# A change to a kernel

A Trainium2 kernel in raw Bass. Each change is traced through the code before it is run; then its result is given, and at the end why.

## The inputs

From the reference program:

~~~python
D_MODEL = 1024
BATCH = 1
SEQ = 512
DEPTH = 1
DEC_BATCH = 8
DEC_SEQ = 4
PAST_LEN = 512
PAGE_SIZE = 128
MIX_WIDTH = D_MODEL
HG_HEADS = 4
HG_DIM = (MIX_WIDTH // 2) // HG_HEADS
HG_WIDTH = HG_HEADS * HG_DIM
HG_CHUNK = 32
MB_HEADS = 8
MB_DIM = (MIX_WIDTH - HG_WIDTH) // MB_HEADS
MB_WIDTH = MB_HEADS * MB_DIM
MB_BLOCK = 256
MB_TOPK = 3
MB_QBLK = 64
IN_WIDTHS = (HG_WIDTH, HG_WIDTH, HG_WIDTH, HG_WIDTH, MB_WIDTH, MB_WIDTH, MB_WIDTH)
IN_PROJ = sum(IN_WIDTHS)
MEM_LEN = 256
XA_HEADS = 4
XA_DIM = D_MODEL // XA_HEADS
N_GROUPS = 4
EXP_PER_GROUP = 8
N_EXPERTS = N_GROUPS * EXP_PER_GROUP
EXP_TOPK = 2
D_EXPERT = D_MODEL
MOE_BLK = 128
RMS_EPS = 1e-6
kernel_name = 'hymba_hgrn2_moba_hmoe_step'
~~~

The reference program's inputs, by name, type and shape:

~~~text
x_prompt: float32 [1, 512, 1024]
x_sample: float32 [8, 4, 1024]
state_hgrn: float32 [1, 8, 4, 128, 128]
cache_moba_k: float32 [1, 40, 128, 8, 64]
cache_moba_v: float32 [1, 40, 128, 8, 64]
cache_mem_k: float32 [1, 8, 256, 4, 256]
cache_mem_v: float32 [1, 8, 256, 4, 256]
page_table: int32 [8, 4]
mem_prompt: float32 [1, 256, 1024]
g_mix: float32 [1, 1024]
w_in: float32 [1, 1024, 3584]
hg_lb: float32 [2, 512]
hg_norm: float32 [1, 128]
w_out: float32 [1, 1024, 1024]
g_cross: float32 [1, 1024]
g_mem: float32 [1, 1024]
w_xq: float32 [1, 1024, 1024]
w_xk: float32 [1, 1024, 1024]
w_xv: float32 [1, 1024, 1024]
w_xo: float32 [1, 1024, 1024]
g_ffn: float32 [1, 1024]
w_grp: float32 [1, 1024, 4]
b_grp: float32 [1, 4]
w_exp: float32 [1, 1024, 32]
b_exp: float32 [1, 32]
w1: float32 [1, 32, 1024, 1024]
w3: float32 [1, 32, 1024, 1024]
w2: float32 [1, 32, 1024, 1024]
g_final: float32 [1024]
~~~

## The kernel

This version passes the check below. Parts that the changes do not touch are left out, as marked.

~~~python
from contextlib import ExitStack
import numpy as np
import concourse.bass as bass
from concourse import mybir
F32 = mybir.dt.float32
U32 = mybir.dt.uint32
I32 = mybir.dt.int32
ACT = mybir.ActivationFunctionType
ALU = mybir.AluOpType
AX = mybir.AxisListType.X
P = 128
D = 1024
KC = D // P
SEQ = 512
NT = SEQ // P
NB, NQ = 8, 4
NS = NB * NQ
TOK = SEQ + NS
TILES = [(i, P) for i in range(NT)] + [(NT, NS)]
HG, HD = 4, 128
CH, SUB = 32, 8
NCH = SEQ // CH
MB, MD = 8, 64
PAGE, NPG, NPHYS = 128, 4, 40
PAST = NPG * PAGE
XH, XD, MEM = 4, 256, 256
MT = MEM // P
NG, EPG = 4, 8
# ... lines 29 to 34 stand in the diff
def constants():
    p = np.arange(P)
    c = {}
    c["c_ident"] = np.eye(P)
    t = np.arange(SEQ)
    tt = t % P
    c["c_maskd"] = ((p[:, None] // SUB == tt[None] // SUB) & (p[:, None] <= tt[None]))
    off = np.zeros((P, 3, SEQ // CH, SUB))
    for j in range(1, CH // SUB):
        for ch in range(NCH):
            s0 = (ch % (P // CH)) * CH
            off[s0:s0 + j * SUB, j - 1, ch, :] = 1
    c["c_masko"] = off.reshape(P, 3 * SEQ // CH * SUB)
    r = np.arange(NS)
    ms = (r[:, None] // NQ == r[None] // NQ) & (r[:, None] <= r[None])
    c["c_masks"] = np.tile(ms, (1, HG))
    c["c_bsel"] = (r[:, None] // NQ == np.arange(NB)[None])
    scan = np.ones(TOK)
    scan[0:SEQ:CH] = 0
    scan[SEQ::NQ] = 0
    c["c_scan"] = np.broadcast_to(scan, (P, TOK))
    x = np.arange(SEQ + SEQ - P)[None] - p[:, None] - (SEQ - P)
    c["c_alibi"] = np.where(x <= 0, x, NEG)
    b, h, q = p // 32, (p % 32) // NQ, p % NQ
    slope = 2.0 ** (-(h + 1.0))
    sb = np.full((P, PAST + 2 * NS), NEG)
    sb[:, :PAST] = -slope[:, None] * (PAST + q[:, None] - np.arange(PAST)[None])
    for g in range(2):
        for k in range(NS):
            ok = (k // NQ == 4 * g + b) & (k % NQ <= q)
            sb[:, PAST + NS * g + k] = np.where(ok, -slope * (q - k % NQ), NEG)
    c["c_sbias"] = sb
# ... lines 67 to 73 stand in the diff
        ("mk_prompt", (1, 1, SEQ, MB, MD)), ("mv_prompt", (1, 1, SEQ, MB, MD)),
        ("xk_prompt", (1, 1, MEM, XH, XD)), ("xv_prompt", (1, 1, MEM, XH, XD)),
        ("hg_sample", (1, NB, HG, HD, HD)), ("mk_sample", (1, NB, NQ, MB, MD)),
        ("mv_sample", (1, NB, NQ, MB, MD))]
IN = {"hq": 0, "hf": 1, "hi": 2, "hg": 3, "mq": 4, "mk": 5, "mv": 6}
WBLOCKS = [("w_in", IN[n], n) for n in ("mk", "hf", "hq", "mq", "mv", "hg", "hi")] + \
          [("w_xk", 0, "xk0"), ("w_xk", 1, "xk1"), ("w_xv", 0, "xv0"), ("w_xv", 1, "xv1"),
           ("w_out", 0, "o0"), ("w_out", 1, "o1"), ("w_xq", 0, "xq0"), ("w_xq", 1, "xq1"),
           ("w_xo", 0, "xo0"), ("w_xo", 1, "xo1")]
WPOS = {n: i for i, (_, _, n) in enumerate(WBLOCKS)}
LAST_HALF = [NT] + list(range(NT))
RING = 6
def plan_jobs():
    jobs = []
    def add(eng, *name):
        jobs.append((name, eng))
    def turned(what, tiles):
        for i, _ in tiles:
            add("A", what, i, 0)
            add("V", what, i, 1)
    def all_of(eng, what, numbers=range(5)):
# ... lines 95 to 213 left out
    add("V", "table")
    return jobs
class Banks:
    def __init__(self, nc, psum, sem):
        self.psum = psum
# ... lines 219 to 228 left out
    def bank(self, *name):
        return self.psum[self.number[name] % RING]
# ... lines 231 to 245 left out
        self.sem, self.n = sem, 0
# ... lines 247 to 252 left out
def step_kernel(nc, a):
    with ExitStack() as ctx:
        def sb(name, shape, dt=F32):
            return ctx.enter_context(nc.sbuf_tensor(name, shape, dt))
        def sem(name):
            return ctx.enter_context(nc.semaphore(name))
# ... lines 259 to 261 left out
        r_mix = sb("r_mix", [P, KC * TOK])
# ... lines 263 to 265 left out
        maskd = sb("maskd", [P, SEQ])
        masko = sb("masko", [P, 3 * P])
        masks = sb("masks", [NS, HG * NS])
        bsel = sb("bsel", [NS, NB])
        scan = sb("scan", [P, TOK])
        alibi = sb("alibi", [P, 2 * SEQ - P])
        sbias = sb("sbias", [P, PAST + 2 * NS])
        mvs = sb("mvs", [NS, 512])
        srows = sb("srows", [P, P])
        before = sb("before", [P, P])
        ones = sb("ones", [P, P])
        iota = sb("iota", [P, P])
        tokid = sb("tokid", [P, 5])
        steps = sb("steps", [P, 8])
        lbl = sb("lbl", [P, 2, HG])
        lb = sb("lb", [P, HG])
        omlb = sb("omlb", [P, HG])
        ghn = sb("ghn", [P, HD])
        ss = sb("ss", [P, 22])
        y0 = sb("y0", [P, 22])
        nt = sb("nt", [P, 4, 22])
        hss = sb("hss", [P, 5, HG])
        hy0 = sb("hy0", [P, 5, HG])
        hnt = nt[:, :, 0:5 * HG].rearrange("p k (i h) -> p k i h", h=HG)
# ... lines 290 to 295 stand in the diff
        gates = sb("gates", [P, 2, 5])
        psum_t = ctx.enter_context(nc.psum_tensor("psum", [P, 8, 512], F32))
        psum = [psum_t[:, n, :] for n in range(8)]
        tok_rows = nc.dram_tensor("tok_rows", [TOK, D], F32, kind="Internal").ap()
        out_rows = nc.dram_tensor("out_rows", [NBLK * CAP, D], F32, kind="Internal").ap()
        def part(buf, at, *shape):
            n = int(np.prod(shape))
            v = buf[:, at:at + n]
            if len(shape) == 1:
                return v
            names = "abcd"[:len(shape)]
            kw = {c: s for c, s in zip(names[1:], shape[1:])}
            return v.rearrange(f"p ({' '.join(names)}) -> p {' '.join(names)}", **kw)
        flat = ring[:, :, :, :].rearrange("p a b n -> p (a b n)")
        W0, KV, TAIL = 0, 8192, 16384
        wslot = [part(flat, W0 + 4096 * n, KC, 512) for n in range(2)]
        xr = part(r_x, 0, 5, D)
        hT = part(r_h, 0, KC, TOK)
        mixT = part(r_mix, 0, KC, TOK)
        hn = [part(r_c, D * n, D) for n in range(2)]
        qh = part(r_c, 0, HG, TOK)
# ... lines 317 to 370 left out
        for name, n in (("lg", 5 * 36), ("g8", 40), ("m8", 40), ("i8f", 5), ("ohg", 20), ("ge", 20), ("gw", 5),
                        ("pr", 5 * 32), ("se", 40), ("me", 40), ("ek", 10), ("ex", 5), ("eid", 10),
                        ("m", 2 * 5 * 32), ("ms", 5 * 32), ("cnt", 32), ("big", 32 * 8), ("ovn", 32),
                        ("ove", 32), ("ovs", 32), ("tmp", 2 * 5 * 32), ("rk", 10), ("qk", 10), ("rr", 10),
                        ("ovk", 10), ("sk", 10), ("t1", 10), ("t2", 10), ("ohs", 2 * 5 * NBLK),
                        ("ohr", 2 * 5 * CAP), ("cmp", XBLK * 32), ("exs", XBLK), ("bias", 36), ("wr", KC * 36)):
# ... lines 377 to 379 left out
        i8 = sb("i8", [P, 5, 8], U32)
        xg = part(r_c, 0, D)
# ... lines 382 to 385 left out
        ys = [part(r_c, 6144 + 512 * n, 512) for n in range(2)]
# ... lines 387 to 389 left out
        J = Banks(nc, psum, sem)
# ... lines 391 to 395 left out
        mem_in = sem("mem_in")
        s0_in = sem("s0_in")
        k_in = [sem(f"k{n}_in") for n in range(3)]
        v_in = sem("v_in")
        xk_in = [sem(f"xk{n}_in") for n in range(3)]
        xv_in = sem("xv_in")
        xr_in = sem("xr_in")
        rtw_in = sem("router_weights_in")
        rooted = sem("rooted")
        normed = sem("normed")
        exped = sem("exped")
        hgd, hga = sem("hg_exponents"), sem("hg_exps")
        zeroed = sem("zeroed")
        head_ready = sem("head_ready")
        o_gated, o_root, heads_done = sem("o_gated"), sem("o_root"), sem("heads_done")
        qkx_done = sem("qx_and_kdx_done")
        s_max, s_exp, s_share, s_prob = sem("s_max"), sem("s_exp"), sem("s_share"), sem("s_prob")
        qx_done = sem("qx_done")
        sc_full, sc_free = sem("sample_scores_full"), sem("sample_scores_free")
        ss_max, ss_exp, ss_prob = sem("ss_max"), sem("ss_exp"), sem("ss_prob")
        xs_max, xs_exp, xs_prob = sem("xs_max"), sem("xs_exp"), sem("xs_prob")
# ... lines 417 to 422 stand in the diff
        a_step, v_step, p_step = sem("act_step"), sem("dve_step"), sem("pool_step")
        wm_in = [sem(f"moe_w{r}_in") for r in range(12)]
        wm_odd_in = [sem(f"moe_odd_w{r}_in") for r in range(4)]
        up_used, down_used = sem("moe_up_weights_used"), sem("moe_down_weights_used")
        xg_in = sem("xg_in")
        xt_full, xt_free = sem("xt_full"), sem("xt_free")
        up_exp, up_free = sem("up_exp"), sem("up_free")
        ht_full, ht_free = sem("ht_full"), sem("ht_free")
        y_free = sem("y_free")
        dve_moe = sem("dve_moe_steps")
        rows_in = [sem(f"out_rows{n}_in") for n in range(2)]
        moe_done, late_stored = sem("moe_done"), sem("late_stored")
        yg_in = [sem(f"yg{n}_in") for n in range(5)]
        fin_out = sem("fin_out")
        block = ctx.enter_context(nc.Block())
        CONSTS = [(ident, "c_ident"), (maskd, "c_maskd"), (masko, "c_masko"), (masks, "c_masks"),
                  (bsel, "c_bsel"), (scan, "c_scan"), (alibi, "c_alibi"), (sbias, "c_sbias"),
                  (before, "c_before"), (ones, "c_ones"), (iota, "c_iota"), (tokid, "c_tokid"),
                  (steps, "c_steps")]
        NCONST = 16 * (len(CONSTS) - 1 + 2)
        x_rows = a["x_prompt"].rearrange("b (i p) d -> p (b i) d", p=P)
# ... lines 444 to 465 left out
        def reused(j, c):
            return not isinstance(j, int) or 2 * j + c >= 2
# ... lines 468 to 470 left out
        def load_pages(eng, pages, dst, pool_name, b, s):
            for j in range(NPG):
                src = a[pool_name][0][bass.ds(pages[b][j], 1)].rearrange("a r h d -> (a r) (h d)")
                eng.dma_start(dst[:, j, :], src).then_inc(s, 16)
        @block.sync
        def _(sp):
            for i in range(NT):
                sp.dma_start(xr[:, i, :], x_rows[:, i, :]).then_inc(x_in[i], 16)
                if i == 0:
                    sp.dma_start(gain[:, :], a["g_mix"].to_broadcast([P, D])).then_inc(gain0_in, 16)
# ... lines 481 to 533 left out
            sp.wait_ge(xg_in, 16)
# ... lines 535 to 562 left out
            n_ov = sp.value_load(ovi[0:1, 0:1], min_val=0, max_val=XBLK)
            with sp.If(n_ov > 0):
                with sp.Fori(0, XBLK // 2) as j:
                    with sp.If(2 * j < n_ov):
                        for u in range(2):
                            ex = sp.value_load(ovi[0:1, bass.ds(2 * j + (u + 1), 1)], min_val=0, max_val=NE - 1)
# ... lines 569 to 571 left out
            for i, r in TILES:
                sp.wait_ge(normed, 18 + i)
                sp.dma_start(y_rows[:, i, :] if i < NT else y_samp, yg[i][0][0:r, :]).then_inc(fin_out, 16)
            sp.wait_ge(fin_out, 80)
        @block.gpsimd
        def _(pool):
            for n, (buf, name) in enumerate(CONSTS):
                if n == 1:
                    pool.wait_ge(x_in[NT], 16)
                full = buf[:, :] if len(buf.shape) == 2 else buf[:, :, :].rearrange("p a b -> p (a b)")
                q = ident_in if name == "c_ident" else const_in
                pool.dma_start(full, a[name]).then_inc(q, 16)
            pool.dma_start(lbl[:, :, :], a["hg_lb"].rearrange("l (h k) -> k l h", k=HD),
                           allow_slow_non_contiguous=True).then_inc(const_in, 16)
            pool.dma_start(ghn[:, :], a["hg_norm"].to_broadcast([P, HD])).then_inc(const_in, 16)
            pool.memset(zeros[:, :], 0.0).then_inc(p_step, 1)
            pool.wait_ge(p_step, 1)
            n = XBLK * CAP * D // P // P
            pool.dma_start(out_rows[NE * CAP:, :].rearrange("(p r) (c d) -> p (r c) d", p=P, d=P),
                           zeros[:, :].unsqueeze(1).to_broadcast([P, n, P])).then_inc(zeros_out, 16)
            pool.wait_ge(normed, 5)
# ... lines 593 to 598 stand in the diff
            pool.dma_start(s0, a["state_hgrn"][0].rearrange("b h k v -> k b h v")).then_inc(s0_in, 16)
            pool.dma_start(gain[:, :], a["g_mem"].to_broadcast([P, D])).then_inc(gain_in, 16)
            J.wait_emptied(pool, "Us", NB - 1)
            pool.dma_start(a["hg_sample"][0].rearrange("b h k v -> k b h v"), s0).then_inc(out_s0, 16)
            pool.wait_ge(normed, 7)
            pool.dma_start(gain[:, :], a["g_cross"].to_broadcast([P, D])).then_inc(gain_in, 16)
            J.wait_filled(pool, "KT", NB - 1, 3)
            pool.dma_start(xr[:, 0:NT, :], x_rows).then_inc(xr_in, 16)
            pool.dma_start(xr[0:NS, NT, :], x_samp).then_inc(xr_in, 16)
            J.wait_filled(pool, "mem", 3, 1)
            pool.wait_ge(out_mem, 32)
            for b in range(NB):
                if b == 2:
                    pool.wait_ge(normed, 12)
                    pool.dma_start(gain[:, :], a["g_ffn"].to_broadcast([P, D])).then_inc(gain_in, 16)
                    J.wait_filled(pool, "XOT", XH - 1, 1)
                if b >= 3:
                    J.wait_filled(pool, "XKT", b - 3, 3)
                pool.dma_start(xkbuf[b % 3], a["cache_mem_k"][0][b].rearrange("(m p) h d -> p m (h d)", p=P))\
                    .then_inc(xk_in[b % 3], 16)
            J.wait_filled(pool, "XOsT", 1, 1)
            wr = rt["wr"].rearrange("p (k n) -> p k n", k=KC)
            pool.dma_start(wr[:, :, 0:NG], a["w_grp"][0].rearrange("(k p) n -> p k n", p=P)).then_inc(rtw_in, 16)
# ... lines 622 to 627 stand in the diff
            pool.wait_ge(rows_out[0], 48)
            pool.wait_ge(rows_out[1], 32)
# ... lines 630 to 646 stand in the diff
                                            bass.IndirectOffsetOnAxis(ap=yidx[0:r, k, i:i + 1], axis=0))\
                        .then_inc(yg_in[i], 16)
        @block.scalar
        def _(act):
            st = Steps(a_step)
            def rstd_root(n, src, width, out_junk):
                r = src.shape[0]
                st.did(act.activation(out_junk, src, ACT.Square, accum_out=ss[0:r, n:n + 1]))
                st.settle(act)
                act.activation(y0[0:r, n:n + 1], ss[0:r, n:n + 1], ACT.Sqrt, scale=1.0 / width, bias=EPS)\
                    .then_inc(rooted, 1)
            def norm_root(n, src):
                r = src.shape[0]
                rstd_root(n, src, D, hn[n % 2][0:r, :])
            def evac(out, *name, view=None):
                J.wait_filled(act, *name)
                src = J.bank(*name)
                J.empties(act.activation(out, view(src) if view else src, ACT.Copy), *name)
            def sample_rows(*what):
                evac(srows[:, :], *what, "rows", view=lambda s: s[:, 0:P])
            def turned(what, i):
                evac(hT[:, 0:4, tok(i)], what, i, 0,
                     view=lambda s: s.rearrange("p (k t) -> p k t", k=4)[:, :, 0:rows(i)])
            def rows_evac(dst, what, i):
# ... lines 671 to 674 left out
                for n in range(4):
                    ins = act.activation(dst[0:NS, P * n:P * (n + 1)], J.bank(what, i)[NS * n:NS * (n + 1), 0:P], ACT.Copy)
# ... lines 677 to 728 left out
            for c in range(5):
                J.wait_filled(act, "mq", c)
                s = J.bank("mq", c)
                if c < 4:
                    ins = act.activation(mqT[:, c, 0:SEQ], s, ACT.Copy, scale=MD ** -0.5)
                else:
                    ins = act.activation(mqT[:, :, SEQ:TOK], s[:, 0:128].rearrange("p (c t) -> p c t", c=4),
                                         ACT.Copy, scale=MD ** -0.5)
# ... lines 737 to 792 left out
            def probs(n):
# ... lines 794 to 796 left out
                act.activation(p, p, ACT.Copy, scale=stat[:, 3, n % 8:n % 8 + 1]).then_inc(s_prob, 1)
# ... lines 798 to 894 left out
            def scaled_q(half, c):
                J.wait_filled(act, "xq", half, c)
                s = J.bank("xq", half, c)
                if c < 4:
                    ins = act.activation(qT[:, 4 * half + c, 0:SEQ], s, ACT.Copy, scale=XD ** -0.5)
                else:
                    ins = act.activation(qT[:, 4 * half:4 * half + 4, SEQ:TOK],
                                         s[:, 0:128].rearrange("p (c t) -> p c t", c=4), ACT.Copy, scale=XD ** -0.5)
# ... lines 903 to 928 left out
            def mem_exps(g):
                act.wait_ge(xs_max, 2 * XH + g + 1)
                act.activation(xsx, psum[6][:, 0:MEM], ACT.Exp, bias=stat[:, 1, 0:1], accum_out=stat[:, 2, 0:1])\
# ... lines 932 to 952 left out
            def stored_and_turned(n):
                i = LAST_HALF[n]
                act.wait_ge(normed, 13 + n)
                act.dma_start(tok_rows[P * i:P * i + rows(i), :], hn[n % 2][0:rows(i), :]).then_inc(rows_out[n % 2], 16)
                turned("h3T", i)
            for n, i in enumerate(LAST_HALF):
                if n >= 2:
                    stored_and_turned(n - 2)
                    J.wait_filled(act, "h3T", LAST_HALF[n - 2], 1)
                    act.wait_ge(rows_out[n % 2], 16 * (n // 2))
                J.wait_emptied(act, "x2", 1, i)
                norm_root(12 + n, xr[0:rows(i), i, :])
            for n in range(3, 5):
                stored_and_turned(n)
            act.wait_ge(r_exp_in, 1)
            act.activation(rt["ge"], rt["ge"], ACT.Exp).then_inc(r_exp, 1)
            act.wait_ge(r_exp_in, 2)
            act.activation(rt["ex"], rt["ex"], ACT.Exp).then_inc(r_exp, 1)
            def rows_turned(j):
                act.wait_ge(xt_full, j + 1)
                act.activation(xT[:, 4:8, :], psum[1].rearrange("p (k t) -> p k t", k=4), ACT.Copy).then_inc(xt_free, 1)
            def gate_exp(j, c):
                u = c % 2
                act.wait_ge(up_used, 16 * j + 8 * (c + 1))
# ... lines 977 to 989 stand in the diff
                    act.dma_start(out_rows[bass.ds(2 * CAP * j + CAP * c, CAP), 512 * half:512 * (half + 1)],
                                  ys[u][CAP * half:CAP * (half + 1), :]).then_inc(rows_in[u], 16)
            def pair(j):
                gate_exp(j, 0)
                down(j, -1)
                gate_exp(j, 1)
                rows_turned(j + 1)
                down(j, 0)
            rows_turned(0)
            gate_exp(0, 0)
            gate_exp(0, 1)
            rows_turned(1)
            down(0, 0)
            pair(1)
            with act.Fori(2, NE // 2 - 1) as j:
                pair(j)
            gate_exp(NE // 2 - 1, 0)
            down(NE // 2 - 1, -1)
# ... lines 1008 to 1014 stand in the diff
                    with act.If(2 * j - NE < n_ov):
# ... lines 1016 to 1024 stand in the diff
            for i, r in TILES:
                act.wait_ge(xr_new, i + 1)
                rstd_root(17 + i, xr[0:r, i, :], D, yg[i][0][0:r, :])
            act.wait_ge(out_mk, 32)
            act.wait_ge(out_mv, 32)
            act.wait_ge(out_s, 16)
            act.wait_ge(out_mem, 32)
            act.wait_ge(out_s0, 16)
        @block.vector
        def _(dve):
            st = Steps(v_step)
            def v(ins):
                st.did(ins)
                st.settle(dve)
            def evac(out, *name, view=None):
                J.wait_filled(dve, *name)
                src = J.bank(*name)
                J.empties(dve.tensor_copy(out, view(src) if view else src), *name)
            def refined(root, mean_src, width, tmp, cols):
                v(dve.reciprocal(root, root))
                v(dve.tensor_scalar(tmp[0], mean_src, 1.0 / width, EPS, ALU.mult, ALU.add))
# ... lines 1046 to 1050 left out
            def norm_scale(n, src, out):
                r = src.shape[0]
                dve.wait_ge(rooted, n + 1)
                y = refined(y0[0:r, n:n + 1], ss[0:r, n:n + 1], D, [nt[0:r, k, n:n + 1] for k in range(3)], 1)
# ... lines 1055 to 1092 left out
            def decayed(h):
# ... lines 1094 to 1101 left out
                st.did(dve.tensor_tensor(cut(t["ta"], SUB, 0, SEQ), b8,
                                         b8[:, :, 3:4].to_broadcast([P, SEQ // SUB, SUB]), ALU.subtract))
                b4 = cut(t["bc"], NQ, SEQ, TOK)
                st.did(dve.tensor_tensor(cut(t["ta"], NQ, SEQ, TOK), b4,
                                         b4[:, :, 1:2].to_broadcast([P, NB, NQ]), ALU.subtract))
                bj = t["b"][:, 0:SEQ].rearrange("p (c j u) -> p j c u", j=CH // SUB, u=SUB)
                qo = t["qo"].rearrange("p (j c u) -> p j c u", j=3, u=SUB)
                for j in range(3):
                    st.did(dve.tensor_tensor(qo[:, j], bj[:, j + 1],
                                             bj[:, j, :, SUB - 1:SUB].to_broadcast([P, NCH, SUB]), ALU.subtract))
                b32 = cut(t["b"], CH, 0, SEQ)
                for j in range(3):
                    n = SUB * (j + 1)
                    st.did(dve.tensor_tensor(kb[j].rearrange("p (c t) -> p c t", t=CH)[:, :, 0:n],
                                             b32[:, :, n - 1:n].to_broadcast([P, NCH, n]), b32[:, :, 0:n], ALU.subtract))
                st.did(dve.tensor_tensor(cut(t["dec"], CH, 0, SEQ), b32[:, :, CH - 1:CH].to_broadcast([P, NCH, CH]),
                                         b32, ALU.subtract))
                bs = cut(t["b"], NQ, SEQ, TOK)
                dve.tensor_tensor(cut(t["dec"], NQ, SEQ, TOK), bs[:, :, NQ - 1:NQ].to_broadcast([P, NB, NQ]),
# ... lines 1121 to 1136 left out
            def weights_inside(h):
                J.wait_filled(dve, "attd", h)
                J.empties(dve.copy_predicated(att[:, h, :], maskd[:, :].bitcast(U32), J.bank("attd", h)), "attd", h)
# ... lines 1140 to 1143 left out
                for j in range(3):
                    st.did(dve.copy_predicated(a4[:, j + 1], masko[:, P * j:P * (j + 1)].bitcast(U32)
                                               .rearrange("p (c u) -> p c u", u=SUB),
                                               s[:, P * j:P * (j + 1)].rearrange("p (c u) -> p c u", u=SUB)))
                J.empties(dve.copy_predicated(atts[0:NS, NS * h:NS * (h + 1)],
                                              masks[:, 0:NS].bitcast(U32), s[0:NS, 3 * P:3 * P + NS]), "atto", h)
            def gated(i):
# ... lines 1151 to 1164 left out
                st.did(dve.tensor_tensor(g3, g3, ghn[0:r, :].unsqueeze(1).to_broadcast([r, HG, HD]), ALU.mult))
# ... lines 1166 to 1197 left out
            def heads_normed(i0, i1, r):
                dve.wait_ge(o_root, 1 if i0 == 0 else 2)
                y = refined(hy0[0:r, i0:i1, :], hss[0:r, i0:i1, :], HD, [hnt[0:r, k, i0:i1, :] for k in range(3)], HG)
                for i in range(i0, i1):
                    g = gh[0:r, i, :].rearrange("p (h v) -> p h v", h=HG)
                    dve.tensor_tensor(g, g, y[:, i - i0, :].unsqueeze(2).to_broadcast([r, HG, HD]), ALU.mult)\
# ... lines 1204 to 1284 left out
            def sample_probs(g):
# ... lines 1286 to 1288 left out
                dve.tensor_tensor(sx[:, 0:PAST], sbias[:, 0:PAST], psum[6], ALU.add).then_inc(sc_free, 1)
# ... lines 1290 to 1395 left out
            def mem_probs(g):
# ... lines 1397 to 1399 left out
                softmax_stats(psum[6][:, 0:MEM], 0, xs_max)
# ... lines 1401 to 1406 left out
                for half in range(2):
                    J.wait_filled(dve, "XOsT", g, half)
                    s = J.bank("XOsT", g, half).rearrange("p (c b m) -> p c b m", c=4, b=4)
                    for h in (2 * half, 2 * half + 1):
                        for u in range(2):
                            ins = dve.tensor_copy(oT[:, 2 * h + u, SEQ + 16 * g:SEQ + 16 * (g + 1)]
                                                  .rearrange("p (b t) -> p b t", b=4),
                                                  s[:, 2 * (h % 2) + u, :, NQ * h:NQ * (h + 1)])
                    J.empties(ins, "XOsT", g, half)
            for b in range(4):
                mem_keys_turned(b)
            mem_probs(0)
            mem_keys_turned(4)
            mem_out(0)
            mem_keys_turned(5)
            mem_out_turned(0)
            mem_keys_turned(6)
            mem_keys_turned(7)
            mem_probs(1)
            mem_out(1)
            lg = rt["lg"].rearrange("p (i n) -> p i n", n=36)
# ... lines 1428 to 1434 stand in the diff
                J.empties(dve.tensor_tensor(lg[0:r, i, :], rt["bias"][0:r, :], J.bank("logit", i)[0:r, 0:36], ALU.add),
                          "logit", i)
            dve.wait_ge(gain_in, 48)
            summed("x2", "h3T", 12, lambda: mem_out_turned(1), logit)
            R = rt
            iota3 = lambda n: iota[:, 0:n].unsqueeze(1).to_broadcast([P, 5, n])
            v(dve.memset(R["g8"], -3e38))
            J.wait_emptied(dve, "logit", NT)
            g8 = R["g8"].rearrange("p (i n) -> p i n", n=8)
            m8 = R["m8"].rearrange("p (i n) -> p i n", n=8)
            v(dve.tensor_copy(g8[:, :, 0:NG], lg[:, :, 0:NG]))
            for i in range(5):
                ins = dve.max(m8[:, i, :], g8[:, i, :])
            v(ins)
            for i in range(5):
                ins = dve.max_index(i8[:, i, :], m8[:, i, :], g8[:, i, :])
            v(ins)
            gi = R["i8f"]
            v(dve.tensor_copy(gi, i8[:, :, 0]))
            ge = R["ge"].rearrange("p (i n) -> p i n", n=NG)
            dve.tensor_tensor(ge, lg[:, :, 0:NG], m8[:, :, 0:1].to_broadcast([P, 5, NG]), ALU.subtract)\
                .then_inc(r_exp_in, 1)
            ohg = R["ohg"].rearrange("p (i n) -> p i n", n=NG)
            v(dve.tensor_tensor(ohg, iota3(NG), gi.unsqueeze(2).to_broadcast([P, 5, NG]), ALU.is_equal))
            pr = R["pr"].rearrange("p (i g e) -> p i g e", i=5, g=NG)
            for i in range(5):
                ins = dve.tensor_tensor(pr[:, i], lg[:, i, NG:36].rearrange("p (g e) -> p g e", g=NG),
                                        ohg[:, i, :].unsqueeze(2).to_broadcast([P, NG, EPG]), ALU.mult)
# ... lines 1463 to 1480 left out
            for k in range(2):
                ins = dve.scalar_tensor_tensor(out=eid[:, k, :], in0=gi, scalar=float(EPG), in1=ek[:, k, :],
# ... lines 1483 to 1486 left out
            for k in range(2):
                ins = dve.tensor_tensor(m[:, k], iota3(NE), eid[:, k, :].unsqueeze(2).to_broadcast([P, 5, NE]), ALU.is_equal)
# ... lines 1489 to 1499 left out
            v(dve.tensor_copy(R["cnt"], s[:, 160:192]))
            tmp = R["tmp"].rearrange("p (k i n) -> p k i n", k=2, i=5)
            rk = R["rk"].rearrange("p (k i) -> p k i", k=2)
            J.empties(dve.tensor_tensor(tmp, m, s[:, 0:160].rearrange("p (i n) -> p i n", i=5).unsqueeze(1)
                                        .to_broadcast([P, 2, 5, NE]), ALU.mult), "rank")
# ... lines 1505 to 1507 left out
            v(dve.tensor_tensor(big, R["cnt"].unsqueeze(2).to_broadcast([P, NE, 8]),
                                steps[:, :].unsqueeze(1).to_broadcast([P, NE, 8]), ALU.is_gt))
# ... lines 1510 to 1514 left out
            v(dve.tensor_tensor(b5, R["rk"].unsqueeze(2).to_broadcast([P, 10, 8]),
                                steps[:, :].unsqueeze(1).to_broadcast([P, 10, 8]), ALU.is_ge))
            v(dve.tensor_reduce(R["qk"], b5, AX, ALU.add))
            v(dve.scalar_tensor_tensor(out=R["rr"], in0=R["qk"], scalar=-float(CAP), in1=R["rk"], op0=ALU.mult, op1=ALU.add))
            tmp = R["tmp"].rearrange("p (a n) -> p a n", a=10)
            v(dve.tensor_tensor(tmp, R["m"].rearrange("p (a n) -> p a n", a=10),
                                R["ovs"].unsqueeze(1).to_broadcast([P, 10, NE]), ALU.mult))
            v(dve.tensor_reduce(R["ovk"], tmp, AX, ALU.add))
            v(dve.tensor_tensor(R["t1"], R["ovk"], R["qk"], ALU.add))
            v(dve.scalar_tensor_tensor(out=R["t1"], in0=R["t1"], scalar=float(NE - 1), in1=R["eid"], op0=ALU.add, op1=ALU.subtract))
            v(dve.tensor_scalar(R["t2"], R["qk"], 0.0, None, ALU.is_gt))
            v(dve.tensor_tensor(R["t1"], R["t1"], R["t2"], ALU.mult))
            v(dve.tensor_tensor(R["sk"], R["eid"], R["t1"], ALU.add))
            v(dve.scalar_tensor_tensor(out=yidx[:, :, :].rearrange("p k i -> p (k i)"), in0=R["sk"], scalar=float(CAP),
                                       in1=R["rr"], op0=ALU.mult, op1=ALU.add))
            ohs = R["ohs"].rearrange("p (a n) -> p a n", n=NBLK)
            ohr = R["ohr"].rearrange("p (a n) -> p a n", n=CAP)
            v(dve.tensor_tensor(ohs, iota[:, 0:NBLK].unsqueeze(1).to_broadcast([P, 10, NBLK]),
                                R["sk"].unsqueeze(2).to_broadcast([P, 10, NBLK]), ALU.is_equal))
            for k in range(2):
                o5 = ohs[:, 5 * k:5 * k + 5, :]
                ins = dve.tensor_tensor(o5, o5, tokid[:, :].unsqueeze(2).to_broadcast([P, 5, NBLK]), ALU.mult)
            v(ins)
            dve.tensor_tensor(ohr, iota[:, 0:CAP].unsqueeze(1).to_broadcast([P, 10, CAP]),
                              R["rr"].unsqueeze(2).to_broadcast([P, 10, CAP]), ALU.is_equal).then_inc(onehots, 1)
            cmp = R["cmp"].rearrange("p (s e) -> p s e", s=XBLK)
            v(dve.tensor_tensor(cmp[0:1], R["ove"][0:1, :].unsqueeze(1).to_broadcast([1, XBLK, NE]),
                                iota[0:1, 0:XBLK].unsqueeze(2).to_broadcast([1, XBLK, NE]), ALU.is_le))
# ... lines 1543 to 1550 stand in the diff
            def gated_product(j, c):
                u = c % 2
                dve.wait_ge(up_exp, 2 * j + (c + 1))
                step = 6 * j + 3 * c
                dve.tensor_scalar(he[u], he[u], 1.0, None, ALU.add).then_inc(dve_moe, 1)
                dve.wait_ge(dve_moe, step + 1)
                dve.reciprocal(he[u], he[u]).then_inc(dve_moe, 1)
                dve.wait_ge(dve_moe, step + 2)
                dve.tensor_tensor(he[u], he[u], psum[2 + 2 * u], ALU.mult).then_inc(dve_moe, 1)
                dve.wait_ge(dve_moe, step + 3)
                if reused(j, c):
                    dve.wait_ge(ht_full, 2 * j + (c - 1))
                dve.tensor_tensor(h2[u], he[u], psum[3 + 2 * u], ALU.mult).then_inc(up_free, 1)
            def pair(j):
                gated_product(j, 0)
                gated_product(j, 1)
                rows_turned(j + 1)
            rows_turned(0)
            pair(0)
            with dve.Fori(1, NE // 2 - 1) as j:
                pair(j)
            gated_product(NE // 2 - 1, 0)
            gated_product(NE // 2 - 1, 1)
            n_ov = dve.value_load(ovi[0:1, 0:1], min_val=0, max_val=XBLK)
            with dve.If(n_ov > 0):
                with dve.Fori(NE // 2, NBLK // 2) as j:
# ... lines 1577 to 1595 left out
        def _(pe):
# ... lines 1597 to 1812 left out
            def scores(b0):
# ... lines 1814 to 1817 left out
                for c in range(4):
                    for b in (b0, b0 + 1):
                        ins = pe.matmul(psum[6][32 * (b % 4):32 * (b % 4) + 32, :], qxm[:, c, b, :], kT[b % 2][:, c, :],
# ... lines 1821 to 1939 left out
            def mem_scores(b0):
# ... lines 1941 to 1946 left out
                for c in range(KC):
                    for b in (b0, b0 + 1):
                        ins = pe.matmul(psum[6][32 * (b % 4):32 * (b % 4) + 32, 0:MEM], qxx[:, c, b, :], xkT[b % 2][:, c, :],
# ... lines 1950 to 1974 left out
                                           ident[:, :])
                    J.fills(ins, "XOsT", g, half)
            mem_keys_turned(0)
            mem_keys_turned(1)
            mem_keys_turned(2)
            pe.wait_ge(qx_done, 2)
            mem_scores(0)
            mem_keys_turned(3)
            mem_scores(2)
            mem_keys_turned(4)
            mem_probs_turned(0)
            mem_out(0)
            mem_keys_turned(5)
            mem_out_turned(0)
            mem_keys_turned(6)
            mem_scores(4)
            mem_keys_turned(7)
            mem_scores(6)
            mem_probs_turned(1)
            mem_out(1)
            wr = rt["wr"].rearrange("p (k n) -> p k n", k=KC)
# ... lines 1996 to 2002 stand in the diff
                for k in range(KC):
                    ins = pe.matmul(J.bank("logit", i)[0:rows(i), 0:36], hT[:, k, tok(i)], wr[:, k, :], start=(k == 0), stop=(k == KC - 1))
                J.fills(ins, "logit", i)
            summed("x2", "xo", oT, "h3T", 12, lambda: mem_out_turned(1), ("XOsT", 1, 1), logit)
            J.wait_free(pe, "rank")
            pe.wait_ge(onehots, 1)
            ms = rt["ms"].rearrange("p (i n) -> p i n", i=5)
            s = J.bank("rank")
            pe.matmul(s[:, 0:NE * NT], before[:, :], ms[:, 0:NT, :], start=True, stop=True, skip_group_check=True)
            pe.matmul(s[:, NE * NT:NE * (NT + 1)], before[0:NS, :], ms[0:NS, NT, :], start=False, stop=True,
                      skip_group_check=True)
            for k, rr in TILES:
                ins = pe.matmul(s[:, NE * (k + 1):NE * (NT + 2)].rearrange("p (i n) -> p i n", n=NE), ones[0:rr, :],
                                ms[0:rr, k, :].unsqueeze(1).to_broadcast([rr, NT + 1 - k, NE]), start=False, stop=True,
                                skip_group_check=True)
            J.fills(ins, "rank")
            J.wait_free(pe, "table")
            pe.wait_ge(onehots, 2)
            ohs = rt["ohs"].rearrange("p (a n) -> p a n", n=NBLK)
            ohr = rt["ohr"].rearrange("p (a n) -> p a n", n=CAP)
            for k in range(2):
                for i, r in TILES:
                    for u in range(2):
                        ins = pe.matmul(J.bank("table")[CAP * u:CAP * (u + 1), 0:NBLK // 2], ohr[0:r, 5 * k + i, :],
                                        ohs[0:r, 5 * k + i, :].rearrange("p (c u) -> p u c", u=2)[:, u, :],
                                        start=(k == 0 and i == 0), stop=(k == 1 and i == NT), skip_group_check=True)
            J.fills(ins, "table")
            pe.wait_ge(routed, 1)
            def rows_turned(j):
                pe.wait_ge(xg_in, 16 * j + 16)
                for k in range(KC):
                    ins = pe.transpose(psum[k // 4][:, P * (k % 4):P * (k % 4 + 1)], xg[:, P * k:P * (k + 1)], ident[:, :])
                ins.then_inc(xt_full, 1)
            def up(j, c):
# ... lines 2037 to 2039 left out
                if reused(j, c):
                    pe.wait_ge(up_free, 2 * j + (c - 1))
                for q in range(4):
                    for m in range(2):
# ... lines 2044 to 2047 left out
                        for kk in range(2):
                            k = 2 * q + kk
                            for half in range(2):
                                ins = pe.matmul(psum[2 + 2 * u + m][CAP * half:CAP * (half + 1), :],
                                                xT[:, k, CAP * u:CAP * (u + 1)],
# ... lines 2053 to 2055 left out
            def down(j, c):
                u = c % 2
                first = isinstance(j, int) and 2 * j + c == 0
                pe.wait_ge(up_free, 2 * j + (c + 1))
                if not first:
                    pe.wait_ge(ht_free, 2 * j + c)
                for n in range(4):
                    ins = pe.transpose(psum[6][:, P * n:P * (n + 1)], h2[u][:, P * n:P * (n + 1)], ident[:, :])
                ins.then_inc(ht_full, 1)
                pe.wait_ge(ht_free, 2 * j + (c + 1))
                if not first:
                    pe.wait_ge(y_free, 2 * j + c)
                for q in range(4):
                    pe.wait_ge(wm_in[8 + q], 32 * j + 16 * (c + 1))
                    for kk in range(2):
                        k = 2 * q + kk
                        for half in range(2):
                            ins = pe.matmul(psum[7][CAP * half:CAP * (half + 1), :],
                                            heT[u][:, k % 4, CAP * (k // 4):CAP * (k // 4 + 1)],
                                            ring[:, 8 + q, kk, 512 * half:512 * (half + 1)],
                                            start=(k == 0), stop=(k == KC - 1), skip_group_check=True)
                    ins.then_inc(down_used, 1)
            def pair(j):
                up(j, 0)
                down(j, -1)
                up(j, 1)
                rows_turned(j + 1)
                down(j, 0)
# ... lines 2084 to 2087 left out
            down(0, 0)
# ... lines 2089 to 2091 left out
            down(NE // 2 - 1, -1)
            up(NE // 2 - 1, 1)
            down(NE // 2 - 1, 0)
            down(NE // 2 - 1, 1)
            n_ov = pe.value_load(ovi[0:1, 0:1], min_val=0, max_val=XBLK)
            with pe.If(n_ov > 0):
                with pe.Fori(NE // 2, NBLK // 2) as j:
                    with pe.If(2 * j - NE < n_ov):
                        rows_turned(j)
                        for u in range(2):
                            up(j, u)
                            down(j, u)
# ... lines 2104 to 2106 left out
def kernel(**inputs):
# ... lines 2108 to 2110 left out
    arrays = {name: np.ascontiguousarray(inputs[name]) for name in INS}
# ... lines 2112 to 2120 left out
~~~

## The check

Each version is built for the chip and then run in the instruction-level simulator with its race detector on. The run must end, and the outputs must be finite and agree with the reference within bounds. A version can fail by a data race, a semaphore race, a deadlock, NaN or inf, wrong values, a read of memory that it has not written, or a refusal by the build. The simulator fills memory that was never written with NaN and refuses most reads of bytes that still belong to an earlier tile.

## Change 1, to the kernel above

~~~diff
--- before.py
+++ after.py
@@ -29,6 +29,7 @@
 NE = NG * EPG
 CAP = 64
 XBLK = 16
+NONE = 1 << 14
 NBLK = NE + XBLK
 EPS = 1e-6
 NEG = -1e30
@@ -67,7 +68,9 @@
     c["c_before"] = (p[:, None] < p[None])
     c["c_ones"] = np.ones((P, P))
     c["c_iota"] = np.broadcast_to(np.arange(P), (P, P))
-    c["c_tokid"] = np.arange(5)[None] * P + p[:, None]
+    c["c_tokid"] = np.arange(5)[None] * P + p[:, None] - NONE
+    c["c_store"] = np.concatenate([(np.arange(NE)[None] * CAP + p[:, None] % CAP) * 2 + p[:, None] // CAP,
+                                   np.broadcast_to(p[:, None] % CAP, (P, NE))], axis=1)
     c["c_steps"] = np.broadcast_to(CAP * np.arange(1, 9), (P, 8))
     return {k: np.ascontiguousarray(v, dtype=np.float32) for k, v in c.items()}
 OUTS = [("y_prompt", (1, SEQ, D)), ("y_sample", (NB, NQ, D)), ("hg_prompt", (1, 1, HG, HD, HD)),
@@ -290,6 +293,9 @@
         dl = sb("dl", [P, HG, NCH + NB])
         stat = sb("stat", [P, 4, 2 * NT])
         table = sb("table", [P, NBLK // 2], U32)
+        sidx = maskd[:, 0:NE].bitcast(U32)
+        store = maskd[:, NE:3 * NE]
+        stmp = maskd[:, 3 * NE:4 * NE]
         zeros = sb("zeros", [P, P])
         yidx = sb("yidx", [P, 2, 5], U32)
         ovi = sb("ovi", [1, 1 + XBLK], I32)
@@ -417,6 +423,7 @@
         xr_new = sem("xr_new")
         r_exp_in, r_exp = sem("router_exp_in"), sem("router_exp")
         onehots, routed = sem("onehots"), sem("routed")
+        stored_ids = sem("store_indices")
         out_mk, out_mv, out_s, out_mem, out_s0 = (sem(f"out_{n}") for n in ("mk", "mv", "s", "mem", "s0"))
         rows_out = [sem(f"rows{n}_out") for n in range(2)]
         zeros_out = sem("zeros_out")
@@ -593,6 +600,9 @@
             pool.memset(part(r_x, 0, 2048), 0.0).then_inc(zeroed, 1)
             pool.memset(part(flat, KV + 7 * TOK + 3 * P, 3 * SEQ), 0.0).then_inc(zeroed, 1)
             pool.memset(atts[:, :], 0.0).then_inc(zeroed, 1)
+            for k in range(NE // XBLK):
+                pool.dma_start(out_rows[XBLK * CAP * k:XBLK * CAP * (k + 1), :].rearrange("(p r) (c d) -> p (r c) d", p=P, d=P),
+                               zeros[:, :].unsqueeze(1).to_broadcast([P, n, P])).then_inc(zeros_out, 16)
             J.wait_filled(pool, "kds", HG - 1)
             pool.dma_start(memx, a["mem_prompt"].rearrange("b (i p) d -> p (b i) d", p=P)).then_inc(mem_in, 16)
             J.wait_filled(pool, "U", NCH - 1)
@@ -622,6 +632,7 @@
             pool.dma_start(wr[:, :, NG:36], a["w_exp"][0].rearrange("(k p) n -> p k n", p=P)).then_inc(rtw_in, 16)
             pool.dma_start(rt["bias"][:, 0:NG], a["b_grp"].to_broadcast([P, NG])).then_inc(rtw_in, 16)
             pool.dma_start(rt["bias"][:, NG:36], a["b_exp"].to_broadcast([P, NE])).then_inc(rtw_in, 16)
+            pool.dma_start(store, a["c_store"]).then_inc(rtw_in, 16)
             pool.wait_ge(normed, 17)
             pool.dma_start(gain[:, :], a["g_final"].to_broadcast([P, D])).then_inc(gain_in, 16)
             pool.wait_ge(routed, 1)
@@ -630,17 +641,29 @@
             def gather(c):
                 if c:
                     pool.wait_ge(xt_full, c)
-                pool.indirect_dma_start(xg, None, tok_rows, bass.IndirectOffsetOnAxis(ap=table[:, c:c + 1], axis=0))\
-                    .then_inc(xg_in, 16)
-            for c in range(NE // 2):
-                gather(c)
+                pool.indirect_dma_start(xg, None, tok_rows, bass.IndirectOffsetOnAxis(ap=table[:, c:c + 1], axis=0),
+                                        bounds_check=TOK - 1, oob_is_err=False).then_inc(xg_in, 16)
+            half_rows = out_rows.rearrange("r (h c) -> (r h) c", h=2)
+            def store_rows(e):
+                pool.wait_ge(y_free, e + 1)
+                if e < 1:
+                    pool.wait_ge(zeros_out, 48)
+                    pool.wait_ge(stored_ids, 1)
+                pool.indirect_dma_start(half_rows, bass.IndirectOffsetOnAxis(ap=sidx[:, e:e + 1], axis=0), ys[e % 2], None,
+                                        bounds_check=2 * NE * CAP - 1, oob_is_err=False).then_inc(rows_in[e % 2], 16)
+            gather(0)
+            gather(1)
+            for e in range(NE):
+                if e % 2 == 0 and 2 <= e // 2 + 1 < NE // 2:
+                    gather(e // 2 + 1)
+                store_rows(e)
             n_ov = pool.value_load(ovi[0:1, 0:1], min_val=0, max_val=XBLK)
             for c in range(NE // 2, NBLK // 2):
                 with pool.If(n_ov > 2 * c - NE):
                     gather(c)
             pool.wait_ge(moe_done, 1)
             for n in range(2):
-                pool.wait_ge(rows_in[n], 32 * NE // 2)
+                pool.wait_ge(rows_in[n], 16 * NE // 2)
             for i, r in TILES:
                 for k in range(2):
                     pool.indirect_dma_start(yg[i][k][0:r, :], None, out_rows,
@@ -977,13 +1000,17 @@
                 if reused(j, c):
                     act.wait_ge(up_free, 2 * j + (c - 1))
                 act.activation(he[u], psum[2 + 2 * u], ACT.Exp, scale=-1.0).then_inc(up_exp, 1)
-            def down(j, c):
+            def down(j, c, late=False):
                 u = c % 2
                 act.wait_ge(ht_full, 2 * j + (c + 1))
                 act.activation(heT[u].rearrange("p c t -> p (c t)"), psum[6], ACT.Copy).then_inc(ht_free, 1)
                 act.wait_ge(down_used, 8 * j + 4 * (c + 1))
-                if reused(j, c):
-                    act.wait_ge(rows_in[u], 32 * (j if c >= 0 else j - 1))
+                if not late:
+                    if reused(j, c):
+                        act.wait_ge(rows_in[u], 16 * (j if c >= 0 else j - 1))
+                    act.activation(ys[u], psum[7], ACT.Copy).then_inc(y_free, 1)
+                    return
+                act.wait_ge(rows_in[u], 32 * j - 16 * (NE // 2))
                 act.activation(ys[u], psum[7], ACT.Copy).then_inc(y_free, 1)
                 act.wait_ge(y_free, 2 * j + (c + 1))
                 for half in range(2):
@@ -1008,7 +1035,7 @@
             gate_exp(NE // 2 - 1, 1)
             down(NE // 2 - 1, 0)
             down(NE // 2 - 1, 1)
-            act.wait_ge(zeros_out, 16)
+            act.wait_ge(zeros_out, 48)
             n_ov = act.value_load(ovi[0:1, 0:1], min_val=0, max_val=XBLK)
             with act.If(n_ov > 0):
                 with act.Fori(NE // 2, NBLK // 2) as j:
@@ -1016,9 +1043,9 @@
                         rows_turned(j)
                         for u in range(2):
                             gate_exp(j, u)
-                            down(j, u)
+                            down(j, u, late=True)
                         for u in range(2):
-                            act.wait_ge(rows_in[u], 32 * j + 32)
+                            act.wait_ge(rows_in[u], 32 * j + (32 - 16 * (NE // 2)))
                         act.activation(nt[0:1, 3, bass.ds(j - NE // 2, 1)], ss[0:1, 0:1], ACT.Copy).then_inc(late_stored, 1)
             act.activation(nt[0:1, 3, 21:22], ss[0:1, 0:1], ACT.Copy).then_inc(moe_done, 1)
             act.activation(nt[0:1, 3, 20:21], ss[0:1, 0:1], ACT.Sqrt)
@@ -1428,7 +1455,7 @@
             def logit(n):
                 i = LAST_HALF[n]
                 if n == 0:
-                    dve.wait_ge(rtw_in, 64)
+                    dve.wait_ge(rtw_in, 80)
                     v(dve.memset(lg, 0.0))
                 r = rows(i)
                 J.wait_filled(dve, "logit", i)
@@ -1543,8 +1570,11 @@
             v(dve.tensor_reduce(R["exs"][0:1], cmp[0:1], AX, ALU.add))
             dve.tensor_scalar(ovi[0:1, 1:1 + XBLK], R["exs"][0:1], float(NE - 1), None, ALU.min)
             v(dve.tensor_copy(ovi[0:1, 0:1], R["ove"][0:1, NE - 1:NE]))
+            v(dve.tensor_tensor(stmp, store[:, NE:2 * NE], R["cnt"], ALU.is_ge))
+            dve.scalar_tensor_tensor(out=sidx, in0=stmp, scalar=float(NONE), in1=store[:, 0:NE], op0=ALU.mult, op1=ALU.add)\
+                .then_inc(stored_ids, 1)
             J.wait_filled(dve, "table")
-            dve.tensor_copy(table[:, :], J.bank("table")[:, 0:NBLK // 2]).then_inc(routed, 1)
+            dve.tensor_scalar(table[:, :], J.bank("table")[:, 0:NBLK // 2], float(NONE), None, ALU.add).then_inc(routed, 1)
             def rows_turned(j):
                 dve.wait_ge(xt_full, j + 1)
                 dve.tensor_copy(xT[:, 0:4, :], psum[0].rearrange("p (k t) -> p k t", k=4)).then_inc(xt_free, 1)
@@ -1996,7 +2026,7 @@
             def logit(n):
                 i = LAST_HALF[n]
                 if n == 0:
-                    pe.wait_ge(rtw_in, 64)
+                    pe.wait_ge(rtw_in, 80)
                 J.wait_free(pe, "logit", i)
                 J.wait_emptied(pe, "h3T", i, 0)
                 J.wait_emptied(pe, "h3T", i, 1)
~~~

### Trace

1. Hunks in order.
- `NONE = 1 << 14`.
- `c_tokid` shifted by -16384; new `c_store`, shape [128, 64].
- `sidx`, `store`, `stmp` are views of `maskd` columns 0:32, 32:96, 96:128.
- New semaphore `stored_ids`.
- Two more zeroing DMAs into `out_rows`, counted on `zeros_out`.
- A fifth DMA on `rtw_in`.
- Pool: bounded gathers into `xg`, indirect scatters from `ys`, `rows_in` now 16 per block.
- Act: `down` gains `late`; the waits on `rows_in` and `zeros_out` are recounted.
- DVE and PE wait for `rtw_in` 80; DVE computes `stmp` and `sidx`; `table` gets +16384.

2. Zeroing. `n = XBLK * CAP * D // P // P` is 64 and is not rebound before the new loop. Each slice has 16*64 = 1024 rows, so (p r) gives r = 8 and c = 8, and 8*8 = 64 matches `n`. Slices 0:1024 and 1024:2048 do not meet the old one from 2048. `zeros` is settled by `pool.wait_ge(p_step, 1)`. The count is 16 + 32 = 48, the total, so both printed waits mean that all three landed.

3. The `maskd` alias. Is the mask still being read when `c_store` lands? Its printed reader is `weights_inside`, `maskd[:, :].bitcast(U32)`. The new DMA follows `J.wait_filled(pool, "XOsT", 1, 1)`, whose PE work needs DVE results from the memory attention, issued and waited for after the HGRN part. The old bytes are dead by then. Left-out lines could use `maskd` again; none printed does. The three views are disjoint, and `maskd` is created above them. Whether the argument dictionary takes `c_store` from `constants()` is in lines left out.

4. `rtw_in`: `w_grp`, `w_exp`, two biases, `store` make 5*16 = 80. DVE and PE both wait for 80, the full total, so `store` is present before DVE reads it.

5. Token table. A filled slot sums one value t-16384 and zeros, then gains 16384, giving t; an empty slot gives 16384. Magnitudes below 2^15 are exact in fp32. The fp32 PSUM input and U32 SBUF output are as in the replaced copy. `TOK - 1` is 543, so empty slots are skipped.

6. Skipped rows leave old bytes in `xg`. Could they be NaN? `xg` is `part(r_c, 0, D)`, the same bytes as `hn[0]`. `LAST_HALF` is 4,0,1,2,3: n = 0, 2, 4 use `hn[0]`, and n = 4 normalises tile 3 with all 128 rows. So every partition holds a finite normalised token; later it holds a token of an earlier block. Each row stays its own column in `xT` and its own row of `ys`, so a stale row cannot leak into a valid one. The tok_rows store's read of `hn[0]` ends by `pool.wait_ge(rows_out[0], 48)`.

7. Scatter indices. `ys` partition 64*half + r holds row r, columns 512*half onward. `c_store` gives (64e + p%64)*2 + p//64; in the `(r h) c` view that is exactly row 64e + r, half p//64. For e = 31, p = 127 the index is (1984+63)*2+1 = 4095, the bound. `cnt` is summed by `ones` over all tiles, so every partition has it. If p%64 >= cnt, 16384 is added, beyond 4095, and the row is dropped. An expert with more than 64 tokens keeps all 64 here; the rest use late blocks. Valid indices within a DMA are distinct, as the Trainium skill's DMA page demands for scatter.

8. DVE order. `v(...)` settles `stmp` before `scalar_tensor_tensor` reads it. The result is at most 20479, written to U32 SBUF and published by `stored_ids`. Pool waits for 1 before scatter 0. `cnt` was settled by its own `v`. All operands start at partition 0, so the quadrant hazard does not arise.

9. Pool order: does it deadlock? It issues gather 0, gather 1, stores 0 and 1, then gather 2 at e = 2, stores 2 and 3, up to gather 15 at e = 28; e = 30 adds none. PE in `pair(j)` does `down(j, -1)`, block 2j-1, before `rows_turned(j + 1)`. Gather j+1 comes after store 2j-1, which needs `y_free` 2j. Act evacuates block 2j-1 before its own `rows_turned(j + 1)`, so 2j is reached. For j = 1: block 1 sets `y_free` 2, store 1 issues, gather 2 issues, PE turns block 2. For j = 14: block 27 gives 28, store 27, gather 15. The tail needs no gather. The cycle is open.

10. `ys` reuse. Act writing block e must follow store e-2. For j = 1, c = 0 the wait is `rows_in[0]` 16, store 0. For c = -1 with j = 2, block 3 waits 16*(2-1) = 16 on `rows_in[1]`, store 1. For j = 15, c = 1, block 31 waits 240, stores 1 to 29. Store e+2 cannot issue until act wrote after store e landed, so one DMA per counter is in flight and an early partial count cannot meet a wait. `y_free` is incremented by the Copy itself, so the scatter reads finished rows.

11. Late blocks. At j = 16 the wait is 512-256 = 256, sixteen stores of 16. Two half stores add 32 to 288, matching `32*16 + 32 - 256`. At j = 17 the entry wait is 288. Pool's final 256 is met without late blocks, and with them `moe_done` comes after the late waits. Act increments `rows_in` only after 256, so Pool's and act's increments are separated. Writes are to rows from 2048, zeroed and waited for.

12. Scatters in DRAM. Store e+1 waits for `y_free`, not for store e's completion, so two scatters may be in flight. Their real rows are disjoint, 64e..64e+63. A detector that treated an indirect write as covering all of `half_rows` would call it a race, but addresses in the actual indices do not meet. Zeroing before scatter is ordered by `zeros_out` 48, and final gathers by 256 on both counters.

13. Gather and `xg`. Gather c waits `xt_full` c, so PE has read block c-1; PE waits for 16j+16. Only one gather is in flight.

14. Weighing. No certain fault turns up. The riskiest new access is the pair of overlapping indirect scatters into `out_rows`, closed by `sidx[:, e:e + 1]` naming disjoint rows; next is stale `xg`, closed by the full 128-row write of `hn[0]` at n = 4. The forecast is a pass, with the remaining doubt on how indirect writes are tracked and on the lines left out.

Verdict before the run: it passes the check (chance of passing: 75 in 100).

### Result

The version passed the check.

## Why change 1 passed

A near version failed with a data race:

~~~text
RaceCondition: Single-core race (core 0)
WRITE(r_mix) without proper synchronization with prior op READ(r_mix) which is DVE instruction #812, but this WRITE is only synchronized with DVE instructions through #811. The current op is SDMA packets on HWDGE queue of SP (qSPDynamicHW) engines 0,1,2,3,4,5,6,7,8,9,10,11,12,13,14,15 (#109 on engine 0).
Prior Instruction I-3965 : DVE TensorTensor out=[dt.float32@maskd_set+96:[[512, 128], [1, 32]]] in=[dt.float32@maskd_set+64:[[512, 128], [1, 32]], dt.float32@r_mix_set+1055:[[4352, 128], [1, 32]]] op=AluOpType.is_ge  update:S[dve_step]++1
[cut]
~~~

From that version to this one:

~~~diff
--- before.py
+++ after.py
@@ -601,4 +601,7 @@
             pool.memset(part(flat, KV + 7 * TOK + 3 * P, 3 * SEQ), 0.0).then_inc(zeroed, 1)
             pool.memset(atts[:, :], 0.0).then_inc(zeroed, 1)
+            for k in range(NE // XBLK):
+                pool.dma_start(out_rows[XBLK * CAP * k:XBLK * CAP * (k + 1), :].rearrange("(p r) (c d) -> p (r c) d", p=P, d=P),
+                               zeros[:, :].unsqueeze(1).to_broadcast([P, n, P])).then_inc(zeros_out, 16)
             J.wait_filled(pool, "kds", HG - 1)
             pool.dma_start(memx, a["mem_prompt"].rearrange("b (i p) d -> p (b i) d", p=P)).then_inc(mem_in, 16)
@@ -644,5 +647,6 @@
             def store_rows(e):
                 pool.wait_ge(y_free, e + 1)
-                if e < 2:
+                if e < 1:
+                    pool.wait_ge(zeros_out, 48)
                     pool.wait_ge(stored_ids, 1)
                 pool.indirect_dma_start(half_rows, bass.IndirectOffsetOnAxis(ap=sidx[:, e:e + 1], axis=0), ys[e % 2], None,
@@ -1032,5 +1036,5 @@
             down(NE // 2 - 1, 0)
             down(NE // 2 - 1, 1)
-            act.wait_ge(zeros_out, 16)
+            act.wait_ge(zeros_out, 48)
             n_ov = act.value_load(ovi[0:1, 0:1], min_val=0, max_val=XBLK)
             with act.If(n_ov > 0):
@@ -1567,9 +1571,9 @@
             dve.tensor_scalar(ovi[0:1, 1:1 + XBLK], R["exs"][0:1], float(NE - 1), None, ALU.min)
             v(dve.tensor_copy(ovi[0:1, 0:1], R["ove"][0:1, NE - 1:NE]))
+            v(dve.tensor_tensor(stmp, store[:, NE:2 * NE], R["cnt"], ALU.is_ge))
+            dve.scalar_tensor_tensor(out=sidx, in0=stmp, scalar=float(NONE), in1=store[:, 0:NE], op0=ALU.mult, op1=ALU.add)\
+                .then_inc(stored_ids, 1)
             J.wait_filled(dve, "table")
             dve.tensor_scalar(table[:, :], J.bank("table")[:, 0:NBLK // 2], float(NONE), None, ALU.add).then_inc(routed, 1)
-            v(dve.tensor_tensor(stmp, store[:, NE:2 * NE], R["cnt"], ALU.is_ge))
-            v(dve.scalar_tensor_tensor(out=sidx, in0=stmp, scalar=float(NONE), in1=store[:, 0:NE], op0=ALU.mult, op1=ALU.add))
-            dve.tensor_copy(nt[0:1, 3, 21:22], stmp[0:1, 0:1]).then_inc(stored_ids, 1)
             def rows_turned(j):
                 dve.wait_ge(xt_full, j + 1)
~~~

The easiest place to break is the lifetime of `R["cnt"]`. The new `is_ge` reads it on DVE, and its bytes lie in `r_mix`, a buffer that an SP DMA later overwrites. Summing the widths listed for `rt` from `lg` to `ms` gives 1055, exactly the `r_mix_set+1055` of the message, so the named read is `cnt`.

In the near version this `is_ge` stood after the `table` instruction carrying `.then_inc(routed, 1)`. The message calls it DVE #812 and finds the SP write ordered only through #811, likely that `table` instruction. The printed chain fits. Pool waits `pool.wait_ge(routed, 1)` before `gather(0)`, gather 0 raises `xg_in`, and SP waits `sp.wait_ge(xg_in, 16)`. The SP write itself is in lines left out.

The passing version puts `v(dve.tensor_tensor(stmp, store[:, NE:2 * NE], R["cnt"], ALU.is_ge))` ahead of the `routed` increment, and `v` settles it before DVE goes on. The following `sidx` instruction reads and writes only `maskd` columns.

The rule comes from the message: a write must be synchronised with the last earlier reader, and a signal raised before that read does not cover it.

On a chip. No chip run of this version is shown, and a pass in the simulator leaves that open.

The trace in hindsight. The forecast was right, but no step closed the risk that the near run exposes. Step 8 came nearest: it checked that `cnt` was written before the read and that `stored_ids` publishes `sidx`. It did not ask who overwrites `r_mix` afterwards, or that `is_ge` precedes `routed`. Step 14 ranked the scatters and stale `xg` highest instead.

The recounted values hold: 48, 80, 4095, 20479, 240, 256 and 288.

Step 3 rested partly on left-out lines for the last `maskd` reader, and step 10 on the printed `reused` rule. The pass settles, for the simulator only, step 12's doubt about two indirect scatters in flight and step 3's about later `maskd` uses.

To carry over. When a change adds a read of a scratch buffer that a DMA later overwrites, check that the read is finished before the increment which, through other engines, releases that DMA.
